# A change to a kernel

A Trainium2 kernel in raw Bass. Each change is traced through the code before it is run; then its result is given, and at the end why.

## The inputs

From the reference program:

~~~python
D_MODEL = 1024
BATCH = 1
SEQ = 512
DEPTH = 1
SSM_GROUP = 16
SSM_WIDTH = D_MODEL // 2
SSM_GROUPS = SSM_WIDTH // SSM_GROUP
SSM_STATE = 64
CONV_WIDTH = D_MODEL
CONV_K = 3
D_FF = 4 * D_MODEL
NORM_EPS = 1e-6
DT_MIN = 1e-3
DT_MAX = 1e-1
SPLIT_SIZES = (SSM_WIDTH, CONV_WIDTH, CONV_WIDTH, CONV_WIDTH, D_MODEL, D_MODEL)
IN_COLS = sum(SPLIT_SIZES)
SPLIT_POINTS = tuple(int(v) for v in np.cumsum(SPLIT_SIZES)[:-1])
CTX_LEN = 256
GRID_W = 64
MIX_W = D_MODEL
F_W = MIX_W // 2
F_GROUPS = 4
F_GROUP_W = F_W // F_GROUPS
DN_W = MIX_W - F_W
DN_HEADS = 4
DK = DN_W // DN_HEADS
DV = DN_W // DN_HEADS
QK_W = DN_HEADS * DK
V_W = DN_HEADS * DV
CONV_CH = 2 * QK_W + V_W
W_IN = F_W + CONV_CH + V_W + 4 * DN_HEADS
CHUNK = 64
N_GROUPS = 4
EXPERTS_PER_GROUP = 8
N_EXPERTS = N_GROUPS * EXPERTS_PER_GROUP
TOP_K = 2
D_EXPERT = D_MODEL // 2
MOE_BLOCK = 128
EPS = 1e-6
_drawn_inputs = setup_inputs
def setup_inputs(seed=0):
    out = dict(first_inputs(seed))
    for name, value in second_inputs(seed + 1).items():
        if name != "x":
            out[name + "_2"] = value
    return out
def setup_inputs(seed=0):
    import zlib
    import numpy as np
    out = dict(_drawn_inputs(seed))
    spreads = {}
    factors = {'lam_re': 64.0,
     'lam_im': 30.208,
     'log_dt': 28.752,
     'ssm_b_re': 39.779,
     'ssm_b_im': 31.544,
     'ssm_c_re': 38.712,
     'ssm_c_im': 40.552,
     'conv_b': 4.546,
     'norm_mlp_g': 2.725,
     'ctx_2': 5.347,
     'c_ctx_2': 8.0,
     'b_mod_2': 4.131,
     'norm1_g_2': 7.313,
     'onorm_g_2': 8.0,
     'norm2_g_2': 4.418,
     'b_group_2': 8.0,
     'b_router_2': 25.938,
     'final_g_2': 8.456}
    for name, (base, spread) in spreads.items():
        noise = np.random.default_rng([zlib.crc32(name.encode()), seed]).standard_normal(out[name].shape)
        drawn = base * np.exp(spread * noise) if base else spread * noise
        out[name] = __import__('jax').numpy.asarray(drawn.astype(out[name].dtype))
    for name, factor in factors.items():
        out[name] = (out[name] * factor).astype(out[name].dtype)
    return out
~~~

## The kernel

This version passes the check below. Parts that the changes do not touch are left out, as marked.

~~~python
from contextlib import ExitStack
import concourse.bass as bass
import numpy as np
from concourse import mybir
F32 = mybir.dt.float32
I32 = mybir.dt.int32
ALU = mybir.AluOpType
ACT = mybir.ActivationFunctionType
AXX = mybir.AxisListType.X
P = 128
D = 1024
T = 512
TC = 256
KD = D // P
KT = T // P
EPS = 1e-6
# ... lines 17 to 19 left out
NJ = 16
F_FF = 4096
H = 4
NE = 32
# ... lines 24 to 33 left out
BLOCKS = [(q, b, RANK_ROWS[r]) for q, r in enumerate(RANK_AT) for b in range(RANK_BLOCKS[r])]
# ... lines 35 to 41 left out
NBO = min(n for n, b in enumerate(BLOCKS) if b[0] == QO)
W_SLOT = (32, 16, 80, 96, 128, 48, 0, 112)
# ... lines 44 to 50 stand in the diff
CO = {}
_n = 0
for _name, _w in (("ident", P), ("ones", P), ("up", P), ("lo", P), ("up_s", P), ("bdu", P), ("bdl", P),
# ... lines 54 to 77 left out
def dense_plan():
    units = []
    def unit(name, groups):
        units.append((name, groups))
# ... lines 82 to 95 left out
    unit("wo0", "DDDD")
    unit("wo1", "DDDD")
    unit("-n2", "AD" * 4)
# ... lines 99 to 109 stand in the diff
            if (h, q) == (1, 2):
                unit("-mc", "D")
                unit("-mb", "D" * 8)
# ... lines 113 to 123 left out
    unit("-gs", "DD")
    unit("-ot", "DDDD")
    unit("wp0", "")
# ... lines 127 to 132 stand in the diff
        (0, 3): (("kk", 3),), (0, 4): (("kq", 3),), (0, 5): (("ktok", 0),), (0, 6): (("vtok", 0), ("ktok", 3)),
        (0, 7): (("vtok", 3), ("ktok", 1)), (0, 8): (("vtok", 1), ("ktok", 2), ("vtok", 2)),
# ... lines 135 to 226 left out
class Count:
    def __init__(self, sem):
        self.sem, self.n = sem, 0
    def done(self, eng, ins):
        self.n += 1
        ins.then_inc(self.sem, 1)
        eng.wait_ge(self.sem, self.n)
def program(nc, a, out):
    units = dense_plan()
    names = [u for u, _ in units if u[0] != "-"]
    first_group, total = {}, 0
# ... lines 238 to 240 left out
        first_group[name] = total
# ... lines 242 to 245 left out
    last_group = {n: first_group[n] + len(ev) for n, ev in units}
# ... lines 247 to 252 left out
    with ExitStack() as ctx:
# ... lines 254 to 256 left out
        def sem(name):
            if name not in sems:
                sems[name] = ctx.enter_context(nc.semaphore(name))
            return sems[name]
        K1 = 256
# ... lines 262 to 268 stand in the diff
        VT = at(104, 8).rearrange("p (c t) -> p c t", c=4)
        CT = at(112, 8).rearrange("p (c t) -> p c t", c=4)
        YB = at(120, 16).rearrange("p (c t) -> p c t", c=KD)
        GC = at(136, 16).rearrange("p (c t) -> p c t", c=KD)
        xn = at(120, 16).rearrange("p (k d) -> p k d", k=KT)
        H1 = at(104, 32).rearrange("p (c t) -> p c t", c=16)
# ... lines 275 to 286 left out
        n2g = at(92, 4)
        modb = at(168, 16)
        ctr = at(80, 8).rearrange("p (k d) -> p k d", k=2)
        xn3 = at(136, 16).rearrange("p (k d) -> p k d", k=KT)
        hcT = at(96, 8).rearrange("p (c t) -> p c t", c=KD)
# ... lines 292 to 313 left out
        R_ = [at(144 + 2 * s, 2) for s in range(2)]
# ... lines 315 to 319 left out
        rawc = at(190, 3)[:, 0:516].rearrange("p (b x) -> p b x", b=2)
# ... lines 321 to 328 left out
        S = at(164, 4).rearrange("p (d h e) -> p d h e", d=2, h=H)
# ... lines 330 to 337 left out
        YO = [at(160 + 2 * s, 2) for s in range(2)]
# ... lines 339 to 347 left out
        YP = at(168, 4).rearrange("p (h n) -> p h n", h=2)
# ... lines 349 to 364 left out
        st = sb("st", [P, 8, 8])
        mc = sb("mc", [P, 4, 8])
# ... lines 367 to 375 left out
        wr = rowsf[:, 0:KD * 36].rearrange("p (k n) -> p k n", k=KD)
        rb = rowsf[:, KD * 36:KD * 36 + 36]
        flat = sm[:].rearrange("p a b -> p (a b)")
# ... lines 379 to 381 left out
        gfb = at(184, 4)
        PB = [ctx.enter_context(nc.psum_tensor(f"pb{n}", [P, 512], F32)) for n in range(8)]
        col = lambda t, n: c1[:, t, n:n + 1]
        b_in_col = lambda n: col(0, n)
        conv_w_col = lambda k, c: col(0, 44 + 8 * k + c)
# ... lines 387 to 398 stand in the diff
                return k8, cols(w_in, 0)
# ... lines 400 to 404 left out
            if name[:2] == "wo":
                return k8, cols(a["w_out"][0], 512 * h)
            if name in ("ga", "gb"):
                return k4, a["w_glu_" + name[1]][0].rearrange("(k p) n -> p k n", p=P)
# ... lines 409 to 417 stand in the diff
                return slot[:, 0:3 * T].rearrange("p (k n) -> p k n", k=3), a["dft_t"].rearrange("(k p) n -> p k n", p=P)
            if name[:2] == "wp":
                return k8, cols(a["w_out_2"][0], 512 * h)
            if name[:3] == "mod":
                return k8, cols(a["w_mod_2"][0], 512 * int(name[3:]))
            raise KeyError(name)
        W = {n: unit_view(n)[0] for n in names}
# ... lines 425 to 439 stand in the diff
        def unit_evacuated(eng, name):
            evacuated(eng, last_group[name] - 1)
        def act_loads(act):
# ... lines 443 to 452 left out
            row_loads.append((ldt[:], a["log_dt"][0].rearrange("(j g) -> j g", g=2)))
# ... lines 454 to 461 stand in the diff
                nc.scalar.activation(junk, src[:, k], ACT.Square, accum_out=st[:, 0, k:k + 1]).then_inc(
                    sem("squares"), 1)
                act.wait_ge(sem("squares"), SQUARES[tag] + k + 1)
        def dve_rstd(dve, chain, nk, width, tag, row=0):
            dve.wait_ge(sem("squares"), SQUARES[tag] + nk)
            chain.done(dve, nc.vector.tensor_scalar(st[:, 1, 0:nk], st[:, 0, 0:nk], 1.0 / width, EPS, ALU.mult, ALU.add))
            nc.vector.tensor_copy(st[:, 2, 0:nk], st[:, 1, 0:nk]).then_inc(sem("means"), 1)
            dve.wait_ge(sem("roots"), NORM[tag] + 1)
            chain.done(dve, nc.vector.reciprocal(st[:, 4, 0:nk], st[:, 3, 0:nk]))
        def act_root(act, nk, tag):
            act.wait_ge(sem("means"), NORM[tag] + 1)
            nc.scalar.activation(st[:, 3, 0:nk], st[:, 2, 0:nk], ACT.Sqrt).then_inc(sem("roots"), 1)
        def dve_scale_rows(dve, src, dst, nk, tag):
            for k in range(nk):
                nc.vector.tensor_scalar(dst[:, k], src[:, k], st[:, 4, k:k + 1], None, ALU.mult).then_inc(
                    sem("rows_scaled"), 1)
        def pe_turn(pe, src, nk, tag, first=0):
# ... lines 479 to 484 left out
                l.then_inc(sem("group_done"), 1)
        def act_turned(act, dst, nk, tag, scale, bias=None, first=0):
            for c in range(KD):
                g = first_group["-" + tag] + first + c
                act.wait_ge(sem("group_done"), g + 1)
                nc.scalar.activation(dst[:, c, 0:nk * P], PB[g % 4][:, 0:nk * P], ACT.Identity, scale=scale(c),
                                     bias=bias(c) if bias else 0.0).then_inc(sem("act_evac"), 1)
# ... lines 492 to 497 left out
            l.then_inc(sem("group_done"), 1)
        def pe_unit_T(pe, name, src, kn, cols=range(4), width=T):
            g0 = first_group[name]
            for i, m in enumerate(cols):
                pe_group(pe, g0 + i, PB[(g0 + i) % 4][:, 0:width], [W[name][:, k, m * P:(m + 1) * P] for k in range(kn)],
                         [src[:, k, 0:width] for k in range(kn)])
        def pe_unit_R(pe, name, src, kn, width=512):
            g0 = first_group[name]
            for k in range(KT):
                pe_group(pe, g0 + k, PB[(g0 + k) % 4][:, 0:width], [src[:, c, k * P:(k + 1) * P] for c in range(kn)],
                         [W[name][:, c, 0:width] for c in range(kn)])
        BETA, G, GCUM, EG, NEG, KDEC, ETOT = range(7)
# ... lines 510 to 513 left out
        def pe_mod(pe):
            pe.wait_ge(sem("mod_unit_used"), 12)
            g = first_group["-mc"]
            evacuated(pe, g - 4)
            for i in range(32):
                o = 128 * i if i < 16 else 6144 + 128 * (i - 16)
                l = nc.tensor.matmul(PB[g % 4][:, i:i + 1], modacc[:, o:o + P], ones[:, 0:1], start=True, stop=True)
            l.then_inc(sem("group_done"), 1)
            g = first_group["-mb"]
            for i in range(8):
                pe_group(pe, g + i, PB[(g + i) % 4][:], [ones], [modacc[:, 2048 + 512 * i:2560 + 512 * i]])
            pe.wait_ge(sem("rows_nc"), 2)
            pe_turn(pe, ctr, 2, "nc")
            unit_evacuated(pe, "-nc")
        def dve_mod(dve, ch, do, bank):
            STT, TT = nc.vector.scalar_tensor_tensor, nc.vector.tensor_tensor
            g = first_group["-mc"]
            ps = bank(g)
            mcf = mc[:].rearrange("p a b -> p (a b)")
            for i in range(2):
                ins = TT(mcf[:, 16 * i:16 * i + 16], ps[:, 16 * i:16 * i + 16], c1[:, 2, 16:32], ALU.add)
                if i:
                    ins.then_inc(sem("dve_evac"), 1)
                    evacuated(dve, g)
                else:
                    do(ins)
            for i in (1, 3):
                STT(mc[:, i], mc[:, i], 1.0, c1[:, 1, 116:124], ALU.add, ALU.mult).then_inc(sem("mc_ready"), 1)
            g = first_group["-mb"]
            dve.wait_ge(sem("bmod_loaded"), 32)
            for i in range(8):
                ps = bank(g + i)
                v = modb[:, 512 * i:512 * i + 512]
                TT(v, ps[:], v, ALU.add).then_inc(sem("dve_evac"), 1)
            evacuated(dve, g + 7)
            do(STT(modb[:, 2048:3072], modb[:, 2048:3072], 1.0, n2g, ALU.add, ALU.mult))
        by_eight = lambda x: x.rearrange("p (q c) -> p c q", c=KD)
        wp_bank = lambda k, h: PB[4 + k + 2 * h] if k < 2 else PB[WPG[k][h] % 4]
        def pe_second(pe):
# ... lines 553 to 568 left out
            l.then_inc(sem("group_done"), 1)
            for name in ("ik", "iv", "iq", "iz", "if"):
                loaded(pe, name)
                g0 = first_group[name]
                for i in range(last_group[name] - g0):
                    src, w = (xT, T) if i < 4 else (hcT, TC)
# ... lines 575 to 593 left out
                l.then_inc(sem("group_done"), 1)
# ... lines 595 to 598 left out
            l.then_inc(sem("group_done"), 1)
# ... lines 600 to 611 left out
                l.then_inc(sem("group_done"), 1)
# ... lines 613 to 619 left out
            l.then_inc(sem("group_done"), 1)
# ... lines 621 to 634 left out
            pe.wait_ge(sem("wr_loaded"), 64)
# ... lines 636 to 643 left out
                l.then_inc(sem("group_done"), 1)
# ... lines 645 to 649 left out
                    mixed_half(k, h, 4 if k < 2 else 0, 8).then_inc(sem("group_done"), 1)
# ... lines 651 to 657 left out
                    l.then_inc(sem("group_done"), 1)
# ... lines 659 to 674 left out
            nc.tensor.matmul(PB[g % 4][:, P:2 * P], ones, both, start=True, stop=True).then_inc(sem("group_done"), 1)
# ... lines 676 to 681 left out
        S_PE = [u for u in N_PE if u[0] in ("kk", "kq", "ktok", "vtok", "ks", "qs", "v", "su", "o")]
# ... lines 683 to 867 left out
                act.wait_ge(sem("group_done"), g + 1)
                act.wait_ge(sem("raw_zero"), 2 if i < 4 else 1)
# ... lines 870 to 875 left out
                nc.scalar.activation(dst, src, ACT.Copy).then_inc(sem("act_evac"), 1)
# ... lines 877 to 883 left out
                act.wait_ge(sem("group_done"), g + i + 1)
                nc.scalar.activation(gT[0:16, o:o + w], PB[(g + i) % 4][0:16, 0:w], ACT.Copy).then_inc(sem("act_evac"), 1)
# ... lines 886 to 905 left out
                act.wait_ge(sem("group_done"), g + 1)
# ... lines 907 to 914 left out
                act.wait_ge(sem("group_done"), g + 1)
# ... lines 916 to 922 left out
                act.wait_ge(sem("group_done"), g + 1)
                dst, src = (fy[:, i // 2, i % 2], PB[g % 4][:]) if i < 4 else (f_mid[0:1], PB[g % 4][0:1])
                nc.scalar.activation(dst, src, ACT.Copy).then_inc(sem("act_evac"), 1)
            for q in range(4):
                g = first_group["dft"] + q
                act.wait_ge(sem("group_done"), g + 1)
# ... lines 929 to 1034 left out
            V.tensor_copy(st[:, 6, 0:KT], st[:, 1, 0:KT]).then_inc(sem("means"), 1)
# ... lines 1036 to 1039 left out
            dve.wait_ge(sem("roots"), NORM["x1"] + 1)
# ... lines 1041 to 1043 left out
            V.memset(raw.rearrange("p b y x -> p (b y x)"), 0.0).then_inc(sem("raw_zero"), 1)
# ... lines 1045 to 1051 left out
                        ins.then_inc(sem("dve_evac"), 1)
# ... lines 1053 to 1094 left out
                STT(zT[:, c], tbuf[:, c % 2], 1.0, bank(g)[:], ALU.add, ALU.mult).then_inc(sem("dve_evac"), 1)
# ... lines 1096 to 1100 left out
                TT(fT[:, c, HALF + 1:T], ps[:, 1:HALF], fold[:, c, HALF - 1:0:-1], ALU.subtract).then_inc(sem("dve_evac"), 1)
# ... lines 1102 to 1105 left out
                TT(mixF[:, q, T - 1:HALF:-1], ps[:, 1:HALF], fold[:, q, 1:HALF], ALU.subtract).then_inc(sem("dve_evac"), 1)
# ... lines 1107 to 1114 left out
            V.tensor_copy(gsc, bank(g)[:, 0:16]).then_inc(sem("dve_evac"), 1)
# ... lines 1116 to 1120 left out
            TT(rb, bank(g + 1)[:, 0:36], rb, ALU.add).then_inc(sem("dve_evac"), 1)
# ... lines 1122 to 1125 left out
                STT(zT[:, h], bank(g)[:], col(1, 124), zT[:, h], ALU.mult, ALU.mult).then_inc(sem("dve_evac"), 1)
# ... lines 1127 to 1130 left out
                V.tensor_copy(lg[:, k], bank(LGG[k])[:, 0:36]).then_inc(sem("dve_evac"), 1)
# ... lines 1132 to 1136 left out
                    dve.wait_ge(sem("group_done"), g + 1)
                    TT(t, wp_bank(k, h)[:], modb[:, c], ALU.mult).then_inc(sem("dve_evac"), 1)
# ... lines 1139 to 1143 left out
            dve.wait_ge(sem("squares"), SQUARES["n5"] + KT)
            do(TS(st[:, 1, 0:KT], st[:, 0, 0:KT], 1.0 / D, EPS, ALU.mult, ALU.add))
            V.tensor_copy(st[:, 2, 0:KT], st[:, 1, 0:KT]).then_inc(sem("means"), 1)
            raw_logits(2)
            dve.wait_ge(sem("roots"), NORM["n5"] + 1)
# ... lines 1149 to 1307 left out
            sp.wait_ge(sem("group_done"), last_group["wp1"])
# ... lines 1309 to 1320 left out
                sp.dma_start(ldt[0:1, :], a["b_group_2"][:, 0:2]).then_inc(sem("ov_end"), 16)
# ... lines 1322 to 1367 left out
                        pool.wait_ge(sem("group_done"), last_group["if"])
# ... lines 1369 to 1625 left out
        def dve_experts(dve, do, between, first_only=False):
# ... lines 1627 to 1632 left out
            def gained(s, step, parts=2):
                x = XG[s].rearrange("p c n -> p (c n)")
                if parts == 4:
                    step(TT(view4(x), view4(PB[s][:]), quarters(8), ALU.mult))
                    return TT(view4(x), view4(x), quarters(0), ALU.add)
                x = view(x)
                step(TT(x, view(PB[s][:]), cols(8), ALU.mult))
                return TT(x, x, cols(0), ALU.add)
# ... lines 1641 to 1680 left out
                    def done(ins):
                        ins.then_inc(sem("ov_dve"), 1)
                        dve.wait_ge(sem("ov_dve"), b * 5 + i)
# ... lines 1684 to 1716 left out
                    sem("squares"), 1)
                act.wait_ge(sem("squares"), SQUARES["n5"] + k + 1)
                for i in range(2):
                    g = XTG[k][i]
                    act.wait_ge(sem("group_done"), g + 1)
                    if k >= 2 and i == 0:
                        act.wait_ge(sem("group_done"), LGG[k - 2] + 1)
                    nc.scalar.activation(x2T[k % 2][:, 4 * i:4 * i + 4].rearrange("p c t -> p (c t)"), PB[g % 4][:], ACT.Copy).then_inc(
                        sem("act_evac"), 1)
# ... lines 1726 to 1737 left out
            nc.scalar.activation(st[:, 6, 0:1], st[:, 7, 0:1], ACT.Sqrt).then_inc(sem("roots"), 1)
            act.wait_ge(sem("roots"), NORM["n6"] + 1)
# ... lines 1740 to 1742 left out
                    sem("squares"), 1)
                act.wait_ge(sem("squares"), SQUARES["n6"] + k + 1)
                nc.scalar.activation(st[:, 3, k:k + 1], st[:, 0, k:k + 1], ACT.Sqrt, scale=1.0 / D,
                                     bias=st[:, 7, 0:1]).then_inc(sem("roots"), 1)
# ... lines 1747 to 1778 left out
            V.tensor_copy(at(160, 8)[:, P * 11:P * 13], bank(g)[:, 0:2 * P]).then_inc(sem("dve_evac"), 1)
# ... lines 1780 to 1907 left out
            def between(n):
                if n in prepare:
                    prepare[n]()
                for j in ADD_AT.get(n, ()):
                    add_rows(j)
# ... lines 1913 to 1919 left out
                dve.wait_ge(sem("roots"), NORM["n6"] + k + 2)
# ... lines 1921 to 1931 left out
        def _(sp):
# ... lines 1933 to 1945 left out
        def _(pe):
# ... lines 1947 to 1995 left out
            for j, (name, m) in enumerate(SSM_PAIRS):
# ... lines 1997 to 2001 left out
                src = YB if name == "co0" else xT
# ... lines 2003 to 2029 left out
            for name in ("wo0", "wo1"):
                loaded(pe, name)
                pe_unit_R(pe, name, GC, KD)
            unit_evacuated(pe, "wo1")
# ... lines 2034 to 2051 stand in the diff
            act_loads(act)
            act.wait_ge(sem("x_loaded"), 16)
            act_squares(act, res, KT, at(136, 4), "n1")
            act_root(act, KT, "n1")
            act.wait_ge(sem("cols_turned"), 2)
            for t, n in enumerate((120, 125, 32)):
                nc.scalar.activation(c1[:, t, 0:n], PB[7][:, t * P:t * P + n], ACT.Copy).then_inc(sem("cols_ready"), 1)
            nc.scalar.activation(sm[:, 0], PB[7][:, 384:384 + NJ], ACT.Copy).then_inc(sem("ldt_col"), 1)
            act.wait_ge(sem("cols_ready"), 3)
            act_turned(act, xT, KT, "n1", lambda c: col(0, 76 + c))
            def group(g, dst, func=ACT.Identity, scale=1.0, bias=0.0):
                act.wait_ge(sem("group_done"), g + 1)
                nc.scalar.activation(dst, PB[g % 4][:], func, scale=scale, bias=bias).then_inc(sem("act_evac"), 1)
# ... lines 2065 to 2108 left out
            g0 = first_group["-n2"]
            for c in range(0, KD, 2):
# ... lines 2111 to 2156 stand in the diff
        @block.vector
        def _(dve):
            V = nc.vector
            ch = Count(sem("dve_step"))
            TT, TS, STT = V.tensor_tensor, V.tensor_scalar, V.scalar_tensor_tensor
# ... lines 2162 to 2242 left out
            for r in range(2):
                for g in range(2):
                    rg = slice(64 * g, 64 * g + 64)
                    src = PB[4 + r][rg, :].rearrange("p (j g c) -> p j g c", j=NJ, g=2)[:, :, g]
# ... lines 2247 to 2295 left out
            def bank(g):
                dve.wait_ge(sem("group_done"), g + 1)
                return PB[g % 4]
            def conv(h, c):
                g = first_group[f"cv{h}"] + c
                ps = bank(g)
                evacuated(dve, first_group[f"cg{h}"] + c)
                STT(VT[:, c], ps[:], b_in_col(20 + 4 * h + c), VT[:, c], ALU.add, ALU.mult).then_inc(sem("dve_evac"), 1)
# ... lines 2304 to 2308 left out
            def conv_gate(h, c):
                g = first_group[f"bg{h}"] + c
                ps = bank(g)
                dve.wait_ge(sem("conv_done"), 4 * h + c + 1)
                STT(YB[:, 4 * h + c], ps[:], b_in_col(4 + 4 * h + c), CT[:, c], ALU.add, ALU.mult).then_inc(sem("dve_evac"), 1)
            def merge_conv(h, c):
                g = first_group[f"co{h}"] + c
                ps = bank(g)
                evacuated(dve, first_group[f"gc{h}"] + c)
                STT(GC[:, 4 * h + c], GC[:, 4 * h + c], 1.0, ps[:], ALU.add, ALU.mult).then_inc(sem("dve_evac"), 1)
# ... lines 2319 to 2334 left out
            for c in range(KD):
                ps = bank(g0 + 2 * c)
                evacuated(dve, g0 + 2 * c + 1)
                evacuated(dve, first_group[f"gs{c // 4}"] + c % 4)
                STT(at(112, 2), at(104 + 2 * (c % 2), 2), 1.0, ps[:], ALU.add, ALU.mult).then_inc(sem("dve_evac"), 1)
# ... lines 2340 to 2345 left out
            for h in range(2):
                for k in range(KT):
                    ps = bank(first_group[f"wo{h}"] + k)
                    v = res[:, k, 512 * h:512 * h + 512]
                    STT(v, ps[:], 0.125, v, ALU.mult, ALU.add).then_inc(sem("dve_evac"), 1)
# ... lines 2351 to 2353 left out
            do(TS(sc[:, 0], sc[:, 0], 0.5, None, ALU.mult))
# ... lines 2355 to 2360 stand in the diff
            def n3_rows(lo, hi, tag):
                dve.wait_ge(sem("squares"), SQUARES["n3"] + 2 * hi)
                do(TS(st[:, 1, lo:hi], st[:, 0, lo:hi], 1.0 / D, EPS, ALU.mult, ALU.add))
                do(TS(st[:, 6, lo:hi], st[:, 1, lo:hi], EPS, None, ALU.mult))
                STT(st[:, 2, lo:hi], st[:, 5, lo:hi], 1.0 / D, st[:, 6, lo:hi], ALU.mult, ALU.add).then_inc(sem("means"), 1)
                dve.wait_ge(sem("roots"), NORM[tag] + 1)
# ... lines 2367 to 2377 stand in the diff
                        if k == 0:
                            ins = TS(acc, W[name][:, k], s_col, None, ALU.mult)
                        else:
                            ins = STT(acc, W[name][:, k], s_col, acc, ALU.mult, ALU.add)
                        if k == KD - 1 and s == jobs[-1][0]:
                            ins.then_inc(sem("mod_unit_used"), 1)
                            dve.wait_ge(sem("mod_unit_used"), m + 1)
                        else:
# ... lines 2386 to 2419 stand in the diff
            TT = nc.gpsimd.tensor_tensor
            for r, w in enumerate(("ssm_b_re", "ssm_b_im")):
# ... lines 2422 to 2429 left out
            pc = Count(sem("pool_step"))
            for j in range(NJ):
                hi = lambda r: tab_h[:, r, j].unsqueeze(2).to_broadcast([P, 16, 32])
                lo = lambda r: tab_l[:, r, j].unsqueeze(1).to_broadcast([P, 16, 32])
# ... lines 2434 to 2437 left out
                for r, (x, y, op) in enumerate(((0, 1, ALU.subtract), (1, 0, ALU.add))):
                    pc.n += 1
                    TT(v(t0), hi(x), lo(0), ALU.mult).then_inc(pc.sem, 1)
                    pc.done(pool, TT(v(t1), hi(y), lo(1), ALU.mult))
                    ins = TT(rot[:, j % 2, r], t0, t1, op)
                    if r:
                        ins.then_inc(sem("rot_ready"), 1)
# ... lines 2445 to 2450 stand in the diff
        'ssm_c_im', 'ssm_d', 'w_glu_a', 'w_glu_b', 'conv_w', 'conv_b', 'w_conv_out', 'w_out', 'norm_mlp_g', 'w_ff1',
        'w_ff2', 'norm_final_g', 'c_2', 'ctx_2', 'c_ctx_2', 'w_mod_2', 'b_mod_2', 'norm1_g_2', 'w_in_2', 'conv_w_2',
# ... lines 2453 to 2470 left out
~~~

## The check

Each version is built for the chip and then run in the instruction-level simulator with its race detector on. The run must end, and the outputs must be finite and agree with the reference within bounds. A version can fail by a data race, a semaphore race, a deadlock, NaN or inf, wrong values, a read of memory that it has not written, or a refusal by the build. The simulator fills memory that was never written with NaN and refuses most reads of bytes that still belong to an earlier tile. The race detector takes semaphore waits and drains, with what follows from them, as order. Queue order serves between TensorE's matmuls and transposes, except in the row-tile case below; on another engine it does not order a compute instruction's write after an earlier compute instruction's read, whatever the distance. It also counts as data races, when nothing orders them, two engines on one PSUM bank and 32-partition quadrant, reads included; two matmuls from different row tiles of one tiling mode into one bank and quadrant; and two Pool instructions in which different Q7 cores both read or both write the same 16 partitions, the cores being counted from each operand's start partition. A wait on an engine's compute instruction covers its earlier compute instructions. Most reads of SBUF or PSUM bytes last written under another tensor's name are refused, padding included.

## Change 1, to the kernel above

~~~diff
--- before.py
+++ after.py
@@ -44,7 +44,8 @@
 EROWS = 576
 XROWS = EROWS * NE
 ZROWS = XROWS // 6
-RSLOTS = 4
+RSLOTS = 3
+FIXED_SLOT = {"wp0": 3, "wp1": 4}
 UNIT = 4096
 MAGIC = 12582912.0
 TWO_PI = 6.2831850051879883
@@ -99,11 +100,11 @@
     m = 0
     for h in range(2):
         for q in range(4):
-            unit(f"f1_{h}{q}", "AAAA")
+            unit(f"f1_{h}{q}", "")
             unit(f"mod{m}", "")
             m += 1
         for q in range(4):
-            unit(f"f2_{h}{q}", "DDDD")
+            unit(f"f2_{h}{q}", "")
             if m < 12:
                 unit(f"mod{m}", "")
                 m += 1
@@ -127,6 +128,15 @@
     unit("wp1", "DDDD" + "AAD" + "DD" + "AAD" + "DD" + "AAD" + "AAD")
     unit("-cn", "D")
     return units
+SEVEN = [f"f{f}_{h}{q}" for h in range(2) for f in (1, 2) for q in range(4)]
+VISITS = ("M1", "M2", "M6", "M5", "M3", "M7", "M4")
+def visit(name, m):
+    return 7 * SEVEN.index(name) + VISITS.index(m)
+SEVEN_DVE = {"f1": 7, "f2": 11}
+LAST_READ = {"f1": {"M2": 1, "M6": 2, "M5": 3, "M3": 4, "M7": 6, "M4": 7},
+             "f2": {"M2": 2, "M6": 3, "M5": 6, "M3": 7, "M7": 8, "M4": 11}}
+def seven_dve(name, step):
+    return sum(SEVEN_DVE[n[:2]] for n in SEVEN[:SEVEN.index(name)]) + step
 CHUNKS = ((4, 5, 0, 1, 2, 3), (5, 4, 3, 2, 1, 0))
 NPAIR = 6
 FILL = {(0, 0): (("ktok", 4), ("vtok", 4)), (0, 1): (("ktok", 5), ("vtok", 5)), (0, 2): (("kk", 0), ("kq", 0)),
@@ -262,7 +272,12 @@
         arena = sb("arena", [P, 193 * K1])
         def at(kib, kib_n):
             return arena[:, int(kib * K1):int((kib + kib_n) * K1)]
-        ring = [at(16 * s, 16) for s in range(RSLOTS)]
+        ring = [at(16 * s, 16) for s in range(RSLOTS)] + [at(48, 16), at(0, 16)]
+        quarter_of = lambda o: at(o, 4).rearrange("p (j c) -> p j c", j=4)
+        WS = [quarter_of(o) for o in (48, 52, 56)]
+        XS = [quarter_of(o) for o in (60, 96, 100)]
+        HS = {(0, 0): [quarter_of(o) for o in (168, 172, 176)], (0, 1): [quarter_of(o) for o in (180, 184, 188)],
+              (1, 0): [quarter_of(o) for o in (168, 172, 176)], (1, 1): [quarter_of(o) for o in (60, 188, 88)]}
         res = at(64, 16).rearrange("p (k d) -> p k d", k=KT)
         xT = at(80, 16).rearrange("p (c t) -> p c t", c=KD)
         U = at(96, 8).rearrange("p (c t) -> p c t", c=4)
@@ -387,12 +402,13 @@
         conv_b_col = lambda c: col(0, 68 + c)
         SSM_PAIRS = [(name, m) for name in ("cv0", "bg0", "cg1", "cv1", "bg1", "gc0", "gc1", "co0") for m in (0, 2)]
         block = ctx.enter_context(nc.Block())
+        def slot_of(name):
+            return FIXED_SLOT[name] if name in FIXED_SLOT else names.index(name) % RSLOTS
         def unit_view(name):
-            slot = ring[names.index(name) % RSLOTS]
+            slot = ring[slot_of(name)]
             cols = lambda w, c0, n=512: w[:, c0:c0 + n].rearrange("(k p) n -> p k n", p=P)
             k8 = slot.rearrange("p (k n) -> p k n", k=8)
             k4 = slot.rearrange("p (k n) -> p k n", k=4)
-            k16 = slot.rearrange("p (k n) -> p k n", k=16)
             h = int(name[-1]) if name[-1].isdigit() else 0
             w_in = a["w_in"][0]
             if name == "u":
@@ -409,9 +425,9 @@
             if name[:2] == "f1":
                 return k8, cols(a["w_ff1"][0], 2048 * int(name[3]) + 512 * int(name[4]))
             if name[:2] == "f2":
-                return k16, a["w_ff2"][0][2048 * int(name[3]):2048 * int(name[3]) + 2048,
-                                          256 * int(name[4]):256 * int(name[4]) + 256].rearrange(
-                                              "(k p) n -> p k n", p=P)
+                f0 = 2048 * int(name[3]) + 1024 * (int(name[4]) // 2)
+                return k8, a["w_ff2"][0][f0:f0 + 1024, 512 * (int(name[4]) % 2):512 * (int(name[4]) % 2) + 512].rearrange(
+                    "(k p) n -> p k n", p=P)
             if name in ("ik", "iv", "iq", "iz", "if"):
                 return k8, cols(a["w_in_2"][0], {"f": 0, "q": 512, "k": 1024, "v": 1536, "z": 2048}[name[1]])
             if name == "dft":
@@ -425,15 +441,24 @@
         mod_units = [n for n in names if n[:3] == "mod"]
         def load_unit(eng, name):
             dst, src = unit_view(name)
-            eng.dma_start(dst, src).then_inc(sem(f"unit_loaded{names.index(name) % RSLOTS}"), 16)
+            eng.dma_start(dst, src).then_inc(sem(f"unit_loaded{slot_of(name)}"), 16)
         def loaded(eng, name):
-            n = names.index(name)
-            eng.wait_ge(sem(f"unit_loaded{n % RSLOTS}"), 16 * (n // RSLOTS + 1))
+            n = 0 if name in FIXED_SLOT else names.index(name) // RSLOTS
+            eng.wait_ge(sem(f"unit_loaded{slot_of(name)}"), 16 * (n + 1))
         def freed(eng, name):
             if name in mod_units:
                 eng.wait_ge(sem("mod_unit_used"), mod_units.index(name) + 1)
+            elif name in SEVEN:
+                visited(eng, name, "M4")
             else:
                 eng.wait_ge(sem("group_done"), last_group[name])
+        def visited(eng, name, m):
+            eng.wait_ge(sem("seven_done"), visit(name, m) + 1)
+        def bank_free(eng, name, m):
+            if m == "M1":
+                eng.wait_ge(sem("seven_act"), SEVEN.index(name) + 1)
+            else:
+                eng.wait_ge(sem("seven_dve"), seven_dve(name, LAST_READ[name[:2]][m]))
         def evacuated(eng, g):
             e, n = groups[g]
             eng.wait_ge(sem({"A": "act_evac", "D": "dve_evac"}[e]), n + 1)
@@ -454,8 +479,135 @@
             for dst, src in row_loads:
                 act.dma_start(dst, src).then_inc(sem("rows_loaded"), 16)
         N_ROWS = 15
+        def quarters(x):
+            return {"11": x[:, 0:4, 0:256], "12": x[:, 0:4, 256:512], "21": x[:, 4:8, 0:256], "22": x[:, 4:8, 256:512]}
+        def left(x):
+            q = quarters(x)
+            return {"11": q["11"], "12": q["21"], "21": q["12"], "22": q["22"]}
+        def left_sums(tt, x, s, after):
+            l = left(x)
+            after(0, tt(s[0], l["21"], l["22"], ALU.add))
+            after(1, tt(s[1], s[0], l["11"], ALU.subtract))
+            after(2, tt(l["21"], l["11"], l["21"], ALU.subtract))
+            after(3, tt(s[2], l["12"], s[1], ALU.subtract))
+        def right_sums(tt, x, t, after):
+            r = quarters(x)
+            after(0, tt(t[0], r["12"], r["11"], ALU.subtract))
+            after(1, tt(t[1], r["22"], t[0], ALU.subtract))
+            after(2, tt(r["12"], r["22"], r["12"], ALU.subtract))
+            after(3, tt(t[2], r["21"], t[1], ALU.subtract))
+        def factors(m, x, s, y, t):
+            l, r = left(x), quarters(y)
+            return {"M1": (l["11"], r["11"]), "M2": (l["12"], r["21"]), "M3": (s[2], r["22"]), "M4": (l["22"], t[2]),
+                    "M5": (s[0], t[0]), "M6": (s[1], t[1]), "M7": (l["21"], r["12"])}[m]
+        def seven_bank(name, m):
+            return PB[4 + visit(name, m) % 4]
+        def seven_operands(name):
+            h, q = int(name[3]), int(name[4])
+            if name[:2] == "f1":
+                return W[name], WS, xT, XS
+            return H1[:, 8 * (q // 2):8 * (q // 2) + 8], HS[h, q // 2], W[name], WS
+        def pe_seven(pe, name):
+            n = SEVEN.index(name)
+            loaded(pe, name)
+            for m in VISITS:
+                if visit(name, m) >= 4:
+                    before = visit(name, m) - 4
+                    bank_free(pe, SEVEN[before // 7], VISITS[before % 7])
+                if name[:2] == "f1":
+                    step = {"M5": 1, "M6": 2, "M7": 3, "M3": 4}.get(m)
+                    if m in ("M5", "M6", "M7", "M4"):
+                        pe.wait_ge(sem("x_sums"), {"M5": 1, "M6": 2, "M7": 3, "M4": 4}[m])
+                else:
+                    if m == "M1":
+                        pe.wait_ge(sem("h_ready"), 16 * int(name[3]) + 8 * (int(name[4]) // 2) + 8)
+                    step = {"M5": 1, "M6": 2, "M7": 3, "M4": 4}.get(m)
+                    if m in ("M5", "M6", "M7", "M3"):
+                        pe.wait_ge(sem("h_sums"), 8 * int(name[3]) + 4 * (int(name[4]) // 2) + {"M5": 1, "M6": 2, "M7": 3, "M3": 4}[m])
+                if step:
+                    pe.wait_ge(sem("w_sums"), 4 * n + step)
+                l, r = factors(m, *seven_operands(name))
+                bank = seven_bank(name, m)
+                for p in range(2):
+                    for j in range(4):
+                        ins = nc.tensor.matmul(bank[:, 256 * p:256 * p + 256], l[:, j, P * p:P * p + P], r[:, j],
+                                               start=(j == 0), stop=(j == 3))
+                ins.then_inc(sem("seven_done"), 1)
+        def pool_seven(pool):
+            TT = nc.gpsimd.tensor_tensor
+            for n, name in enumerate(SEVEN):
+                h, q = int(name[3]), int(name[4])
+                def weight_sum(i, ins):
+                    ins.then_inc(sem("w_sums"), 1)
+                    pool.wait_ge(sem("w_sums"), 4 * n + i + 1)
+                    if n and i == 0:
+                        visited(pool, SEVEN[n - 1], "M6")
+                    if n and i == 2:
+                        visited(pool, SEVEN[n - 1], "M3" if SEVEN[n - 1][:2] == "f1" else "M4")
+                def hidden_sum(i, ins):
+                    ins.then_inc(sem("h_sums"), 1)
+                    pool.wait_ge(sem("h_sums"), 8 * h + 4 * (q % 2) + i + 1)
+                if name[:2] == "f2" and q < 2:
+                    pool.wait_ge(sem("h_ready"), 16 * h + 8 * q + 8)
+                    left_sums(TT, H1[:, 8 * q:8 * q + 8], HS[h, q], hidden_sum)
+                loaded(pool, name)
+                if n:
+                    visited(pool, SEVEN[n - 1], "M5")
+                (left_sums if name[:2] == "f1" else right_sums)(TT, W[name], WS, weight_sum)
+        def hidden_quarter(name, c):
+            f0 = 4 * int(name[4])
+            return H1[:, f0 + 2 * (c[0] == "2"):f0 + 2 * (c[0] == "2") + 2, 256 * (c[1] == "2"):256 * (c[1] == "2") + 256]
+        in_two = lambda bank: bank[:].rearrange("p (a b) -> p a b", a=2)
+        sum_f2 = flat[:, 0:512]
+        def act_second_product(act, name):
+            before = SEVEN[SEVEN.index(name) - 1]
+            if before[:2] == "f2":
+                act.wait_ge(sem("seven_dve"), seven_dve(before, 10))
+            visited(act, name, "M1")
+            nc.scalar.activation(sum_f2, seven_bank(name, "M1")[:], ACT.Copy).then_inc(sem("seven_act"), 1)
+        def act_first(act, name, relu):
+            visited(act, name, "M1")
+            nc.scalar.activation(hidden_quarter(name, "21"), in_two(seven_bank(name, "M1")), ACT.Copy).then_inc(sem("seven_act"), 1)
+            for c, m in (("11", "M2"), ("12", "M3"), ("22", "M7"), ("21", "M4")):
+                x = hidden_quarter(name, c)
+                bank_free(act, name, m)
+                relu.done(act, nc.scalar.activation(x, x, ACT.Relu))
+                nc.scalar.activation(x, x, ACT.Square).then_inc(sem("h_ready"), 1)
+        def dve_first(dve, name, between):
+            c11, c12, c21, c22 = (hidden_quarter(name, c) for c in ("11", "12", "21", "22"))
+            bank_free(dve, name, "M1")
+            for step, (m, dst, x, rows_of_mod) in enumerate((
+                    ("M2", c11, c21, 2), ("M6", c21, c21, 0), ("M5", c22, c21, 1), ("M3", c12, c22, 2), ("M7", c21, c21, 0),
+                    ("M7", c22, c22, 1), ("M4", c21, c21, 2))):
+                visited(dve, name, m)
+                nc.vector.tensor_tensor(dst, x, in_two(seven_bank(name, m)), ALU.add).then_inc(sem("seven_dve"), 1)
+                dve.wait_ge(sem("seven_dve"), seven_dve(name, step + 1))
+                between(rows_of_mod)
+        def dve_second_product(dve, name, between, last):
+            d0 = 512 * (int(name[4]) % 2)
+            def into_res(c, src):
+                for p in range(2):
+                    k = p + 2 * (c[0] == "2")
+                    v = res[:, k, d0 + 256 * (c[1] == "2"):d0 + 256 * (c[1] == "2") + 256]
+                    ins = nc.vector.scalar_tensor_tensor(v, src[:, 256 * p:256 * p + 256], r_sq[:, k:k + 1], v, ALU.mult, ALU.add)
+                return ins
+            bank_free(dve, name, "M1")
+            for step, (c, m, rows_of_mod) in enumerate((
+                    ("11", None, 0), ("11", "M2", 2), (None, "M6", 0), ("12", None, 0), ("22", "M5", 0), ("12", "M5", 1),
+                    ("12", "M3", 2), (None, "M7", 0), ("21", None, 0), ("22", None, 0), ("21", "M4", 3))):
+                if m:
+                    visited(dve, name, m)
+                if c:
+                    ins = into_res(c, seven_bank(name, m) if m else sum_f2)
+                else:
+                    ins = nc.vector.tensor_tensor(sum_f2, sum_f2, seven_bank(name, m)[:], ALU.add)
+                ins.then_inc(sem("seven_dve"), 1)
+                dve.wait_ge(sem("seven_dve"), seven_dve(name, step + 1))
+                between(rows_of_mod)
+                if last and m:
+                    last(m)
         SQUARES = {"n1": 0, "n2": 4, "nc": 8, "n3": 10, "n5": 18, "n6": 22}
-        NORM = {tag: i for i, tag in enumerate(("n1", "nc", "n3", "n3b", "x1", "n5", "n6"))}
+        NORM = {tag: i for i, tag in enumerate(("n1", "nc", "n3", "x1", "n5", "n6"))}
         r_sq = st[:, 2, 4:8]
         def act_squares(act, src, nk, junk, tag):
             for k in range(nk):
@@ -2034,18 +2186,10 @@
             pe_turn(pe, res, KT, "n2")
             evacuated(pe, last_group["-n2"] - 2)
             unit_evacuated(pe, "-n2")
-            for h in range(2):
-                for q in range(4):
-                    loaded(pe, f"f1_{h}{q}")
-                    if h == 1 and q == 0:
-                        pass
-                    pe_unit_T(pe, f"f1_{h}{q}", xT, KD)
-                unit_evacuated(pe, f"f1_{h}3")
-                for q in range(4):
-                    loaded(pe, f"f2_{h}{q}")
-                    if (h, q) == (1, 3):
-                        pe_mod(pe)
-                    pe_unit_R(pe, f"f2_{h}{q}", H1, 16, 256)
+            for name in SEVEN:
+                if name == "f2_13":
+                    pe_mod(pe)
+                pe_seven(pe, name)
             pe_second(pe)
         @block.scalar
         def _(act):
@@ -2111,46 +2255,50 @@
                 act.wait_ge(sem("group_done"), g0 + c + 1)
                 nc.scalar.activation(xT[:, c], PB[(g0 + c) % 4][:], ACT.Copy, scale=col(1, c)).then_inc(sem("act_evac"), 1)
             act_squares(act, res, KT, at(152, 4), "n2")
-            act.dma_start(gfb, a["norm_final_g"].rearrange("(o d) -> o d", o=1).to_broadcast([P, D])).then_inc(
-                sem("gfb_loaded"), 16)
-            act.dma_start(modb, a["b_mod_2"][:, 2048:6144].to_broadcast([P, 4096])).then_inc(sem("bmod_loaded"), 16)
             act.dma_start(wg, a["w_in_2"][0][:, 2560:2576].rearrange("(k p) n -> p k n", p=P)).then_inc(sem("wg_loaded"), 16)
             act.dma_start(gkb[:, 0], a["dt_bias_2"].rearrange("o d h -> o (d h)").to_broadcast([P, 8])).then_inc(
                 sem("wg_loaded"), 16)
             act.dma_start(gkb[:, 1], a["a_log_2"].rearrange("o d h -> o (d h)").to_broadcast([P, 8])).then_inc(
                 sem("wg_loaded"), 16)
             relu = Count(sem("relu_done"))
-            for h in range(2):
-                for c in range(16):
-                    g = first_group[f"f1_{h}{c // 4}"] + c % 4
-                    act.wait_ge(sem("group_done"), g + 1)
-                    relu.done(act, nc.scalar.activation(at(188 + 2 * (c % 2), 2), PB[g % 4][:], ACT.Relu))
-                    nc.scalar.activation(H1[:, c], at(188 + 2 * (c % 2), 2), ACT.Square).then_inc(sem("act_evac"), 1)
-            act.dma_start(ctr, a["ctx_2"][0].rearrange("(k p) d -> p k d", p=P)).then_inc(sem("ctx_loaded"), 16)
-            act.dma_start(n2g, a["norm2_g_2"].to_broadcast([P, D])).then_inc(sem("bmod_loaded"), 16)
-            wr_src = lambda w: a[w][0].rearrange("(p k) n -> p k n", p=P)
-            act.dma_start(wr[:, :, 0:4], wr_src("w_group_2")).then_inc(sem("wr_loaded"), 16)
-            act.dma_start(wr[:, :, 4:36], wr_src("w_router_2")).then_inc(sem("wr_loaded"), 16)
-            act.dma_start(rb[:, 0:4], a["b_group_2"].to_broadcast([P, 4])).then_inc(sem("wr_loaded"), 16)
-            act.dma_start(rb[:, 4:36], a["b_router_2"].to_broadcast([P, NE])).then_inc(sem("wr_loaded"), 16)
-            act.wait_ge(sem("ctx_loaded"), 16)
-            act_squares(act, ctr, 2, at(88, 4), "nc")
-            act_root(act, 2, "nc")
-            act.wait_ge(sem("mc_ready"), 2)
-            act_turned(act, hcT, 2, "nc", lambda c: mc[:, 3, c:c + 1], lambda c: mc[:, 2, c:c + 1])
+            for name in SEVEN:
+                if name == "f1_10":
+                    visited(act, "f2_03", "M4")
+                    act.dma_start(gfb, a["norm_final_g"].rearrange("(o d) -> o d", o=1).to_broadcast([P, D])).then_inc(
+                        sem("gfb_loaded"), 16)
+                if name[:2] == "f1":
+                    act_first(act, name, relu)
+                else:
+                    act_second_product(act, name)
+                if name == "f1_13":
+                    visited(act, "f1_13", "M4")
+                    act.dma_start(ctr, a["ctx_2"][0].rearrange("(k p) d -> p k d", p=P)).then_inc(sem("ctx_loaded"), 16)
+                    act.dma_start(n2g, a["norm2_g_2"].to_broadcast([P, D])).then_inc(sem("bmod_loaded"), 16)
+                    wr_src = lambda w: a[w][0].rearrange("(p k) n -> p k n", p=P)
+                    act.dma_start(wr[:, :, 0:4], wr_src("w_group_2")).then_inc(sem("wr_loaded"), 16)
+                    act.dma_start(wr[:, :, 4:36], wr_src("w_router_2")).then_inc(sem("wr_loaded"), 16)
+                    act.dma_start(rb[:, 0:4], a["b_group_2"].to_broadcast([P, 4])).then_inc(sem("wr_loaded"), 16)
+                    act.dma_start(rb[:, 4:36], a["b_router_2"].to_broadcast([P, NE])).then_inc(sem("wr_loaded"), 16)
+                if name == "f2_10":
+                    act.wait_ge(sem("ctx_loaded"), 16)
+                    act_squares(act, ctr, 2, at(100, 4), "nc")
+                if name == "f2_11":
+                    act_root(act, 2, "nc")
+                    visited(act, "f2_11", "M4")
+                    act.dma_start(modb, a["b_mod_2"][:, 2048:6144].to_broadcast([P, 4096])).then_inc(sem("bmod_loaded"), 16)
+                if name == "f2_12":
+                    act.wait_ge(sem("mc_ready"), 2)
+                    act_turned(act, hcT, 2, "nc", lambda c: mc[:, 3, c:c + 1], lambda c: mc[:, 2, c:c + 1])
             for k in range(KT):
                 for n, src in enumerate((res, xn3)):
                     if n:
                         act.wait_ge(sem("gained_ready"), k + 1)
                     else:
-                        evacuated(act, first_group["f2_13"] + k)
-                    nc.scalar.activation(at(88, 4), src[:, k], ACT.Square, accum_out=st[:, (0, 5)[n], k:k + 1]).then_inc(
+                        bank_free(act, "f2_13", "M3" if k < 2 else "M4")
+                    nc.scalar.activation(at(104, 4), src[:, k], ACT.Square, accum_out=st[:, (0, 5)[n], k:k + 1]).then_inc(
                         sem("squares"), 1)
                     act.wait_ge(sem("squares"), SQUARES["n3"] + 2 * k + n + 1)
-                if k >= 2:
-                    lo = (0, 3)[k - 2]
-                    act.wait_ge(sem("means"), NORM["n3"] + k - 1)
-                    nc.scalar.activation(st[:, 3, lo:k + 1], st[:, 2, lo:k + 1], ACT.Sqrt).then_inc(sem("roots"), 1)
+            act_root(act, KT, "n3")
             act.wait_ge(sem("means"), NORM["x1"] + 1)
             nc.scalar.activation(st[:, 7, 0:KT], st[:, 1, 0:KT], ACT.Sqrt).then_inc(sem("roots"), 1)
             act_second(act, group)
@@ -2355,6 +2503,12 @@
             g0 = first_group["-n2"]
             for c in range(1, KD, 2):
                 TS(xT[:, c], bank(g0 + c)[:], col(1, c), None, ALU.mult).then_inc(sem("dve_evac"), 1)
+            evacuated(dve, last_group["-n2"] - 2)
+            evacuated(dve, last_group["-n2"] - 1)
+            def moving_sum(i, ins):
+                ins.then_inc(sem("x_sums"), 1)
+                dve.wait_ge(sem("x_sums"), i + 1)
+            right_sums(TT, xT, XS, moving_sum)
             dve.wait_ge(sem("squares"), SQUARES["n2"] + KT)
             do(TS(st[:, 1, 0:KT], st[:, 0, 0:KT], 1.0 / D, EPS, ALU.mult, ALU.add))
             do(V.reciprocal(r_sq, st[:, 1, 0:KT]))
@@ -2367,11 +2521,15 @@
                 do(V.reciprocal(st[:, 4, lo:hi], st[:, 3, lo:hi]))
                 for k in range(lo, hi):
                     TS(xn3[:, k], xn3[:, k], st[:, 4, k:k + 1], None, ALU.mult).then_inc(sem("rows_scaled"), 1)
-            def mod(m):
-                name = f"mod{m}"
-                loaded(dve, name)
-                jobs = [(0, 512 * m)] + ([(8, 6144 + 512 * m)] if m < 4 else [])
-                for k in range(KD):
+            mod_rows = Count(None)
+            def mod(n):
+                for _ in range(n):
+                    m, k = divmod(mod_rows.n, KD)
+                    mod_rows.n += 1
+                    name = f"mod{m}"
+                    if k == 0:
+                        loaded(dve, name)
+                    jobs = [(0, 512 * m)] + ([(8, 6144 + 512 * m)] if m < 4 else [])
                     for s, o in jobs:
                         acc = modacc[:, o:o + 512]
                         s_col = sc[:, 0, s + k:s + k + 1]
@@ -2386,34 +2544,29 @@
                             ch.n += 1
                             ins.then_inc(ch.sem, 1)
                     dve.wait_ge(ch.sem, ch.n)
-            for name in names[names.index("f1_00"):]:
-                if name[:3] == "mod":
-                    mod(int(name[3:]))
-                if name[:2] == "f2":
-                    q = int(name[4])
-                    for k in range(KT):
-                        g = first_group[name] + k
-                        ps = bank(g)
-                        v = res[:, k, 256 * q:256 * q + 256]
-                        STT(v, ps[:, 0:256], r_sq[:, k:k + 1], v, ALU.mult, ALU.add).then_inc(sem("dve_evac"), 1)
-                        if name == "f2_13":
-                            evacuated(dve, g)
-                            TT(xn3[:, k], res[:, k], gfb, ALU.mult).then_inc(sem("gained_ready"), 1)
-                        if name == "f2_13" and k == 2:
-                            n3_rows(0, 3, "n3")
-                    if name == "f2_11":
-                        dve.wait_ge(sem("squares"), SQUARES["nc"] + 2)
-                        do(TS(st[:, 1, 0:2], st[:, 0, 0:2], 1.0 / D, EPS, ALU.mult, ALU.add))
-                        V.tensor_copy(st[:, 2, 0:2], st[:, 1, 0:2]).then_inc(sem("means"), 1)
-                        dve.wait_ge(sem("roots"), NORM["nc"] + 1)
-                        do(V.reciprocal(st[:, 4, 0:2], st[:, 3, 0:2]))
-                        for k in range(2):
-                            TS(ctr[:, k], ctr[:, k], st[:, 4, k:k + 1], None, ALU.mult).then_inc(sem("rows_nc"), 1)
-                    if name == "f2_12":
-                        dve.wait_ge(sem("gfb_loaded"), 16)
-                        dve_mod(dve, ch, do, bank)
-                        V.memset(rawc.rearrange("p b x -> p (b x)"), 0.0).then_inc(sem("raw_zero"), 1)
-            n3_rows(3, KT, "n3b")
+            def gained(m):
+                if m == "M6":
+                    V.memset(rawc.rearrange("p b x -> p (b x)"), 0.0).then_inc(sem("raw_zero"), 1)
+                for k in {"M3": (0, 1), "M4": (2, 3)}.get(m, ()):
+                    TT(xn3[:, k], res[:, k], gfb, ALU.mult).then_inc(sem("gained_ready"), 1)
+            for name in SEVEN:
+                between = mod if SEVEN.index(name) < 12 else lambda n: None
+                if name[:2] == "f1":
+                    dve_first(dve, name, between)
+                else:
+                    dve_second_product(dve, name, between, gained if name == "f2_13" else None)
+                if name == "f2_11":
+                    dve.wait_ge(sem("squares"), SQUARES["nc"] + 2)
+                    do(TS(st[:, 1, 0:2], st[:, 0, 0:2], 1.0 / D, EPS, ALU.mult, ALU.add))
+                    V.tensor_copy(st[:, 2, 0:2], st[:, 1, 0:2]).then_inc(sem("means"), 1)
+                    dve.wait_ge(sem("roots"), NORM["nc"] + 1)
+                    do(V.reciprocal(st[:, 4, 0:2], st[:, 3, 0:2]))
+                    for k in range(2):
+                        TS(ctr[:, k], ctr[:, k], st[:, 4, k:k + 1], None, ALU.mult).then_inc(sem("rows_nc"), 1)
+                if name == "f2_12":
+                    dve.wait_ge(sem("gfb_loaded"), 16)
+                    dve_mod(dve, ch, do, bank)
+            n3_rows(0, KT, "n3")
             dve_second(dve, ch, do, bank)
         @block.gpsimd
         def _(pool):
@@ -2445,6 +2598,7 @@
                         pool.wait_ge(sem("rot_ready"), j + 1)
                     else:
                         pc.done(pool, ins)
+            pool_seven(pool)
             pool_delta(pool, pc)
             pool_experts(pool)
 _INS = ['x', 'norm_mix_g', 'w_in', 'b_in', 'lam_re', 'lam_im', 'log_dt', 'ssm_b_re', 'ssm_b_im', 'ssm_c_re',
~~~

### Trace

1. The hunks in order.
 - Constants: `RSLOTS` 4→3, and `FIXED_SLOT` gives wp0 slot 3 and wp1 slot 4.
 - Plan: f1/f2 lose their group strings. `SEVEN`, `VISITS`, `LAST_READ` and `seven_dve` appear.
 - Arena: ring is 0/16/32 plus 48 and 0. WS is 48/52/56, XS is 60/96/100, and HS is 168..192 or 60/188/88.
 - Loads: `slot_of`, an f2 unit becomes 1024 rows × 512 columns, and `freed` uses `seven_done`.
 - New helpers: the Winograd sums and products on PE, Pool, ACT and DVE, in banks 4-7, with `sum_f2 = flat[:, 0:512]`. `NORM` drops n3b.
 - PE loop, ACT loop (DMAs moved, junk moved to 100 and 104), DVE `right_sums`, `mod` by rows, the DVE loop, and Pool's `pool_seven`.

2. Algebra. `left_sums` gives S1=A21+A22, S2=S1−A11, S3=A11−A21 (in place), S4=A12−S2. `right_sums` gives T1=B12−B11, T2=B22−T1, T3=B22−B12 (in place) and B21−T2. `left` swaps q12 and q21, which suits a transposed stationary operand. In f1, c21=M1, c11=M1+M2, c21+=M6, c22=c21+M5, c12=c22+M3, c21 and c22 both +=M7, then c21+=M4. This is C11, C12=M1+M6+M5+M3, C22=M1+M6+M5+M7 and C21=M1+M6+M7+M4, with M4 carrying the sign. In f2, `sum_f2` is M1, then +M6, then +M7, and M5 goes into both 22 and 12. The same four sums result.

3. Shapes. A bank holds two 256-column halves, and `in_two` matches `hidden_quarter`'s [P,2,256]. The second half's `start` clears the bank's written bits, not data (the Trainium skill's PSUM page), and the first half is finished by then. f2_q takes H1 chunks 8·(q//2).., weight rows 1024·(q//2) and columns 512·(q%2), and `into_res` uses the same d0. All DVE operations have one PSUM input at most, and Pool touches SBUF only.

4. Bank reuse. Visits run 0..111 on banks 4+v%4. f1_00: M3 (visit 4) waits for M1's ACT copy; M7 for M2, step 1; M4 for M6, step 2. f1_01's M1 (visit 7) waits for M5, step 3. In f2, M5 is last read in step 6, M3 in 7, M7 in 8, M4 in 11, as `LAST_READ` says. f2_13's M4 (visit 111) waits for M6, step 3. No such step needs a later product, so no cycle appears. First use of banks 4-7 follows `unit_evacuated(pe, "-n2")` and its ACT companion, which cover the earlier ACT and DVE reads.

5. Pool against PE. Before WS[0] is rewritten Pool waits for the previous M5, before WS[1] for M6, and before WS[2] for M3 (f1) or M4 (f2); these are the products that read s/t 0, 1, 2. PE waits for `4 * n + step` before M5, M6, M7 and M3/M4. The in-place quarter is read only by M7, after step 3. Could a slot be reloaded while Pool reads it? `freed` waits for M4. In f1, M3 precedes it and waits for sum 4; in f2, M4 itself does.

6. Hidden sums. f2_h0 makes HS[h,0] and f2_h1 makes HS[h,1], counted 8h+4(q%2)+i+1. PE waits for 8h+4(q//2)+step. `h_ready` rises four per f1 unit: 8, 16, 24, 32 at the gates. f2_11's sums into 60 and 88 need 32, so f1_13's M4, hence the last reads of XS[0] and xT, are done. f1_10 overwrites H1 only after its own M1 or M2, behind f2_03 on PE, and Pool's own writes there are ordered through `h_sums`.

7. xT sums. `evacuated(last-2)` is ACT's column 6 and `last-1` is DVE's column 7, so every xT column has landed. PE waits for `x_sums` 1, 2, 3 and 4 for M5, M6, M7 and M4. M1, M2 and M3 read r11, r21 and r22, which are never altered.

8. Ring with three slots. The count of names before f1_00 is partly left out. From the printed families (u, cv/cg/bg, gc, co, gs, ga/gb, wo) it comes to 17, making ik 45, iz 48, if 49, dft 50, wp0 51 and wp1 52. Under four slots wp0 and wp1 were at 48 and 0, exactly the fixed slots, and iz, if and dft keep 0, 16 and 32. The SP loader is left out. If it frees the unit `RSLOTS` back for wp0 and wp1 too, wp0 waits for iz, and wp1 for `if`, which on PE follows iz. WS and HS readers ended long before. Each fixed slot has its own semaphore, waited once at 16.

9. Mod rows. f1 calls give 2+0+1+2+0+1+2=8 and f2 calls 2+1+2+3=8. Twelve units give 96 rows, twelve mods of eight, and index<12 covers f1_00..f1_13. mod0 ends with f1_00, so the load of f1_02, which needs that slot under the ordinary rotation, is not stuck.

10. Moved DMAs. gfb (184) waits for f2_03 M4, after HS[0,1] is dead. ctr (80) and n2g (92) wait for f1_13 M4, so xT is dead; HS[1,1][2] is 88..92, between them. modb (168..184) waits for f2_11 M4, after HS[1,0]'s last use. `bmod_loaded` is awaited at the full 32. Junk at 100 is XS[2], dead after f1_13. Junk at 104 is H1[:,0:2], last read in f2_11. rawc (190..) is zeroed after `visited` M6 of f2_13, the last reader of HS[1,1][1] at 188..192. The memset is the tightest overlap and closes there.

11. Order among engines at nc. ACT squares ctr in f2_10; DVE sends means after f2_11; ACT's root follows its f2_11 copy, so DVE's wait on roots is met. `pe_mod` sits before f2_13 with 12 mods done. DVE reaches `dve_mod` after f2_12, and ACT reaches `act_turned` after its f2_12 copy. `evacuated(pe, g - 4)` now names an -n2 group, since f1/f2 hold none, and it is done. No cycle.

12. ACT and `sum_f2`. The next copy waits for `seven_dve(before, 10)`, and step 10 is the last read of the sum. After an f1 unit, earlier ACT waits on DVE cover it. Does another live value sit in flat 0:512? The slices of `flat` (lines 379 to 381), and where wg and gkb lie, are left out, so this stays open.

13. End of f2_13. Step 7 completes rows 0 and 1 in all columns; step 11 completes 2 and 3. `gained` runs after each wait, and ACT's `bank_free` uses M3 and M4 for the same rows. `n3_rows(0, KT)` waits for eight squares and `act_root(act, KT, "n3")` matches NORM 2; x1 becomes 3 on both sides. `r_sq` in st[:,2,4:8] is disjoint from 0:4.

14. Weighing. No printed line gives a fault. The riskiest new access is Pool's rewrite of WS and HS beside PE, closed by the `visited` waits and the `h_ready` chain; what remains open is the unseen use of `flat` and rounding of the Winograd form near routing ties. The forecast is a pass.

Verdict before the run: it passes the check (chance of passing: 77 in 100).

### Result

The version passed the check. It also gave the right result on a Trainium2 chip.

## Why change 1 passed

A near version deadlocked:

~~~text
DeadlockException: Deadlock detected!
simulate(): machine quiescent with 13 timeline(s) still parked — deadlock:
  Core 0: DVE waits for ACT, ACT waits for DVE.
  The program has branches, so an instruction said to be still to come may never run.
  Core 0: DVE is stuck at I-9985 (TensorScalarPtr, kernel.py:2556): squares (Sem192) is 8 and must be >= 10. ACT I-7491 (Activation, kernel.py:614) would add 1, but comes 8 instructions after I-7481, where ACT is stuck; 17 more instructions would add to it.
[cut]
~~~

From that version to this one:

~~~diff
--- before.py
+++ after.py
@@ -2271,19 +2271,23 @@
                 else:
                     act_second_product(act, name)
-            visited(act, "f1_13", "M4")
-            act.dma_start(ctr, a["ctx_2"][0].rearrange("(k p) d -> p k d", p=P)).then_inc(sem("ctx_loaded"), 16)
-            act.dma_start(n2g, a["norm2_g_2"].to_broadcast([P, D])).then_inc(sem("bmod_loaded"), 16)
-            wr_src = lambda w: a[w][0].rearrange("(p k) n -> p k n", p=P)
-            act.dma_start(wr[:, :, 0:4], wr_src("w_group_2")).then_inc(sem("wr_loaded"), 16)
-            act.dma_start(wr[:, :, 4:36], wr_src("w_router_2")).then_inc(sem("wr_loaded"), 16)
-            act.dma_start(rb[:, 0:4], a["b_group_2"].to_broadcast([P, 4])).then_inc(sem("wr_loaded"), 16)
-            act.dma_start(rb[:, 4:36], a["b_router_2"].to_broadcast([P, NE])).then_inc(sem("wr_loaded"), 16)
-            act.wait_ge(sem("ctx_loaded"), 16)
-            act_squares(act, ctr, 2, at(100, 4), "nc")
-            act_root(act, 2, "nc")
-            visited(act, "f2_11", "M4")
-            act.dma_start(modb, a["b_mod_2"][:, 2048:6144].to_broadcast([P, 4096])).then_inc(sem("bmod_loaded"), 16)
-            act.wait_ge(sem("mc_ready"), 2)
-            act_turned(act, hcT, 2, "nc", lambda c: mc[:, 3, c:c + 1], lambda c: mc[:, 2, c:c + 1])
+                if name == "f1_13":
+                    visited(act, "f1_13", "M4")
+                    act.dma_start(ctr, a["ctx_2"][0].rearrange("(k p) d -> p k d", p=P)).then_inc(sem("ctx_loaded"), 16)
+                    act.dma_start(n2g, a["norm2_g_2"].to_broadcast([P, D])).then_inc(sem("bmod_loaded"), 16)
+                    wr_src = lambda w: a[w][0].rearrange("(p k) n -> p k n", p=P)
+                    act.dma_start(wr[:, :, 0:4], wr_src("w_group_2")).then_inc(sem("wr_loaded"), 16)
+                    act.dma_start(wr[:, :, 4:36], wr_src("w_router_2")).then_inc(sem("wr_loaded"), 16)
+                    act.dma_start(rb[:, 0:4], a["b_group_2"].to_broadcast([P, 4])).then_inc(sem("wr_loaded"), 16)
+                    act.dma_start(rb[:, 4:36], a["b_router_2"].to_broadcast([P, NE])).then_inc(sem("wr_loaded"), 16)
+                if name == "f2_10":
+                    act.wait_ge(sem("ctx_loaded"), 16)
+                    act_squares(act, ctr, 2, at(100, 4), "nc")
+                if name == "f2_11":
+                    act_root(act, 2, "nc")
+                    visited(act, "f2_11", "M4")
+                    act.dma_start(modb, a["b_mod_2"][:, 2048:6144].to_broadcast([P, 4096])).then_inc(sem("bmod_loaded"), 16)
+                if name == "f2_12":
+                    act.wait_ge(sem("mc_ready"), 2)
+                    act_turned(act, hcT, 2, "nc", lambda c: mc[:, 3, c:c + 1], lambda c: mc[:, 2, c:c + 1])
             for k in range(KT):
                 for n, src in enumerate((res, xn3)):
~~~

The easiest place to break is the order of ACT's context-norm work against DVE. After f2_11, DVE waits at `dve.wait_ge(sem("squares"), SQUARES["nc"] + 2)`, that is 10, before it starts f2_12. ACT must therefore issue `act_squares(act, ctr, 2, at(100, 4), "nc")` without waiting for f2_12 on DVE. The passing code does so under `if name == "f2_10"`; the root follows the f2_11 copy, and `act_turned` the f2_12 copy.

The near version put all of this after the unit loop. There ACT first had to finish `act_second_product` for f2_13, which waits for `seven_dve(before, 10)`: step 10 of f2_12, which DVE had not begun. The message agrees: squares is 8 (four from n1, four from n2) and must be 10, ACT waits for DVE, and the missing increment comes 8 instructions after ACT's stuck one. That I-7481 is f2_13's copy is likely; the message does not name its wait. The "17 more" also fits: one nc square, eight n3, four n5, four n6.

The deciding rule comes from the code: ACT issues in program order, so work that DVE awaits must precede any ACT wait on later DVE work. The message confirms the resulting cycle. The passing version gave the right result on the chip as well.

The trace in hindsight. The forecast was right. Step 11 decided it: it followed squares, means, roots and `mc_ready` between ACT and DVE and found no cycle, which is exactly what the near version broke. Recounted: 16 units and 112 visits; visit 111 waits for visit 107, M6 at step 3; mod rows 8 per unit over 12 units, 96; NORM 2 for n3 and 3 for x1.

Step 8 rested on the left-out SP loader and part of the unit plan, step 12 on left-out slices of `flat`, and step 4's remark on earlier users of banks 4-7 on left-out lines. The passing result settles these doubts for this run, as well as the rounding doubt of step 14.

To carry over. When a side task is moved among units that two engines process in lockstep, list for each engine which unit's wait stands before each increment the other awaits. Here the squares must be issued before ACT waits on the DVE unit that follows DVE's own wait for them.
